# A change to a kernel

A Trainium2 kernel in raw Bass. Each change is traced through the code before it is run; then its result is given, and at the end why.

## The inputs

From the reference program:

~~~python
D_MODEL = 2048
BATCH = 1
SEQ = 256
DEPTH = 1
D_HGRN = D_MODEL // 2
HGRN_HEAD_DIM = 128
HGRN_HEADS = D_HGRN // HGRN_HEAD_DIM
D_CONV = D_MODEL - D_HGRN
D_MIX = D_HGRN + D_CONV
CONV_WIDTH = 3
CHUNK = 64
D_FF = -(-8 * D_MODEL // (3 * 256)) * 256
EPS = 1e-6
SPLIT_SIZES = (D_HGRN, D_HGRN, D_HGRN, D_HGRN, D_HGRN, D_CONV, D_CONV, D_CONV)
D_IN_PROJ = sum(SPLIT_SIZES)
SPLIT_OFFSETS = [int(o) for o in np.cumsum(SPLIT_SIZES)[:-1]]
N_HEADS_MLA = 8
Q_LORA_RANK = 512
KV_LORA_RANK = 512
QK_NOPE_DIM = 128
QK_ROPE_DIM = 64
QK_HEAD_DIM = QK_NOPE_DIM + QK_ROPE_DIM
V_HEAD_DIM = 128
MLA_WIDTH = N_HEADS_MLA * V_HEAD_DIM
N_HEADS_SB = 8
SB_HEAD_DIM = 128
SB_WIDTH = N_HEADS_SB * SB_HEAD_DIM
D_FF_2 = -(-8 * D_MODEL // (3 * 256)) * 256
D_IN = Q_LORA_RANK + KV_LORA_RANK + QK_ROPE_DIM + 3 * SB_WIDTH + 2 * D_MODEL
Q_BLOCK = 128
ROPE_THETA = 10000.0
_drawn_inputs = setup_inputs
def setup_inputs(seed=0):
    out = dict(first_inputs(seed))
    for name, value in second_inputs(seed + 1).items():
        if name != "x":
            out[name + "_2"] = value
    return out
def setup_inputs(seed=0):
    import zlib
    import numpy as np
    out = dict(_drawn_inputs(seed))
    spreads = {}
    factors = {'hgrn_norm_w': 6.934,
     'ffn_norm_w': 4.356,
     'final_norm_w': 2.677,
     'g_norm1_2': 7.138,
     'g_norm2_2': 4.209,
     'g_q_latent_2': 8.0,
     'g_kv_latent_2': 8.0,
     'g_q_head_2': 8.0,
     'g_k_head_2': 8.0}
    for name, (base, spread) in spreads.items():
        noise = np.random.default_rng([zlib.crc32(name.encode()), seed]).standard_normal(out[name].shape)
        drawn = base * np.exp(spread * noise) if base else spread * noise
        out[name] = __import__('jax').numpy.asarray(drawn.astype(out[name].dtype))
    for name, factor in factors.items():
        out[name] = (out[name] * factor).astype(out[name].dtype)
    return out
~~~

## The kernel

This version passes the check below. Parts that the changes do not touch are left out, as marked.

~~~python
import math
import concourse.bass as bass
from concourse import mybir
P = 128
T = 256
D = 2048
KT = D // P
FF = 5632
FC = FF // P // 2
HEADS = 8
EPS = 1e-6
NEG = -1.0e30
ALU = mybir.AluOpType
ACT = mybir.ActivationFunctionType
AX_X = mybir.AxisListType.X
F32 = mybir.dt.float32
F32R = mybir.dt.float32r
# ... lines 18 to 24 stand in the diff
        ("conv", 24), ("lb", 16), ("gql", 4), ("gkl", 4), ("gqn", 1), ("gkn", 1), ("gqp", 1), ("gqs", 1),
        ("gkp", 1), ("gks", 1), ("freq", 1), ("sgn", 1), ("eps", 1), ("eps2", 1), ("lnsc", 1), ("one", 1), ("zero", 1)]
CONSTS = ["ident", "ones", "trif", "trib", "strict", "sbm"]
PHASE1 = [("q6", 0), ("z", 0), ("v", 0), ("z", 1), ("q", 6), ("c", 0), ("z", 2), ("c", 1), ("b", 0), ("z", 3), ("v", 4), ("z", 4), ("c", 2), ("c", 3), ("z", 5), ("b", 2), ("g", 0), ("g", 2), ("z", 6), ("c", 4), ("c", 5), ("z", 7), ("b", 4), ("g", 4), ("g", 6), ("c", 6), ("c", 7), ("b", 6)]
EVLAG = 3
PELAG = 4
G, SPL, LA = 8, 5, 3
LA0 = 8 // G
ADA0 = 9
LEVELS = [64, 32, 16, 8, 4, 2, 1]
def offsets(parts):
    out, at = {}, 0
    for name, n in parts:
        out[name] = at
        at += n
    return out, at
COL, NCOL = offsets(COLS)
def weight_order():
    o = []
    def n(w, ns, ks):
        o.append((w, "n", list(ns), list(ks)))
    def k(w, ns, ks):
        o.append((w, "k", list(ns), list(ks)))
    Q, ZF, ZB, V, G, CB, CC, CH = (8 * i for i in range(8))
    a = range(16)
    for what, j in PHASE1:
        if what == "q6":
            k("w_in", range(Q, Q + 6), a)
        elif what == "q":
            n("w_in", [Q + j, Q + j + 1], a)
        elif what == "v":
            k("w_in", range(V + j, V + j + 4), a)
        elif what == "z":
            n("w_in", [ZF + j, ZB + j], a)
        elif what == "g":
            n("w_in", [G + j, G + j + 1], a)
        elif what == "c":
            n("w_in", [CC + j, CH + j], a)
        else:
            n("w_in", [CB + j, CB + j + 1], a)
    for half in (range(8, 16), range(0, 8)):
        for j in range(0, 16, 2):
            n("w_out", [j, j + 1], half)
    for c in range(2):
        for j in range(FC):
            n("w_gate_up", [FC * c + j, 2 * FC + FC * c + j], a)
        for j in range(0, 16, 2):
            n("w_down", [j, j + 1], range(FC * c, FC * c + FC))
    k("w_in2", range(0, 6), a)
    n("w_in2", [6, 7], a)
    n("w_in2", [8], a)
    SQ, SK, SV, GA, GB = 9, 17, 25, 33, 49
    def sb(hp):
        if hp % 2 == 0:
            k("w_in2", range(SV + 2 * hp, SV + 2 * hp + 4), a)
        for h in (2 * hp, 2 * hp + 1):
            n("w_in2", [SQ + h, SK + h], a)
    def mla(hp):
        n("w_uq", [2 * hp, 2 * hp + 1], range(4))
        n("w_uq", [8 + hp], range(4))
        n("w_ukv", [2 * hp, 2 * hp + 1], range(4))
        if hp % 2 == 0:
            k("w_ukv", range(8 + 2 * hp, 12 + 2 * hp), range(4))
    sb(0)
    for hp in range(4):
        mla(hp)
        if hp < 3:
            sb(hp + 1)
    for j in range(0, 16, 2):
        n("w_in2", [GA + j, GA + j + 1], a)
    for j in range(0, 16, 2):
        n("w_mla", [j, j + 1], range(8))
    for j in range(0, 16, 2):
        n("w_in2", [GB + j, GB + j + 1], a)
        n("w_sb", [j, j + 1], range(8))
    for j in range(0, 16, 2):
        n("w_out2", [j, j + 1], a)
    for c in range(2):
        if c == 0:
            k("w_ffn_in", [0, 2 * FC, 1, 2 * FC + 1, 2, 2 * FC + 2], a)
# ... lines 105 to 142 left out
class Buf:
    def __init__(self, ap):
        self.ap = ap
        self.free = []
        self.busy = False
    def take(self):
        assert not self.busy
        self.busy = True
        return list(self.free)
    def drop(self, *tokens):
        self.free = list(tokens)
        self.busy = False
class Ring:
    def __init__(self, bufs):
        self.bufs = bufs
        self.n = 0
    def ready(self):
        return not self.bufs[self.n % len(self.bufs)].busy
    def next(self):
        b = self.bufs[self.n % len(self.bufs)]
# ... lines 163 to 169 left out
def build(nc, io, names):
# ... lines 171 to 207 left out
        def get(self, cols, dt=F32, size=4):
            n = (cols * size + 31) // 32 * 32
            for s in self.spans:
                if s[0] + n <= s[1]:
                    s[0] += n
                    return sb(s[0] - n, cols, dt)
            raise AssertionError(("no room", self.spans, n))
    psum = [nc.psum_tensor(f"bank{i}", [P, 512], F32).__enter__()[:, :] for i in range(8)]
    M = Ring([Buf(psum[i]) for i in range(4)])
    S = [Buf(psum[4 + i]) for i in range(4)]
# ... lines 218 to 224 left out
    s_pe, s_act, s_dve, s_pool = sem("s_pe"), sem("s_act"), sem("s_dve"), sem("s_pool")
# ... lines 226 to 230 left out
    def dve(fn, *w, s=s_dve):
        return DV.put(fn, w, s)
# ... lines 233 to 235 left out
    def need_table(func):
        name = TABLES.get(func, table[0])
# ... lines 238 to 240 left out
    def af(out, in_, func, *w, scale=1.0, bias=None, accum=None, s=s_act):
        need_table(func)
        def go(e):
            kw = {}
            if bias is not None:
                kw["bias"] = bias
# ... lines 247 to 250 left out
    def tt(out, a, b, op, *w, s=s_dve):
        return dve(lambda e: e.tensor_tensor(out, a, b, op), *w, s=s)
    def stt(out, a, c, b, op0, op1, *w, s=s_dve):
        return dve(lambda e: e.scalar_tensor_tensor(out, a, c, b, op0, op1), *w, s=s)
    def tsc(out, a, c1, c2, op0, op1, *w):
        if op1 is None:
            return dve(lambda e: e.tensor_scalar(out, a, c1, None, op0), *w)
        return dve(lambda e: e.tensor_scalar(out, a, c1, c2, op0, op1), *w)
# ... lines 259 to 272 left out
    cact = sb(at["cact"], D)
    def col(name, j=0, n=1):
        return cols[:, COL[name] + j:COL[name] + j + n]
    XO, _ = offsets([("ada", 96), ("lb", 16), ("c1", 16), ("la", 16), ("t0", 16), ("cA", 16), ("cB", 16), ("wp", 16),
                     ("gqk", 1), ("sq", 1), ("sk", 1), ("mx", 8), ("sum", 8)])
    def cx(name, j=0, n=1):
        return colx[:, XO[name] + j:XO[name] + j + n]
# ... lines 280 to 282 left out
    X = sb(at["X"], KT * T)
# ... lines 284 to 302 left out
                                         raw_free[slot], s_raw[slot], 16), slot)
            raw_state["issued"] += 1
    def issue_first():
        for i in range(2):
            c = slice(1024 * i, 1024 * i + 1024)
            raw_tok[("w", 0, i)] = (load(10 + i, rawt[0][:, c], io["stream"][0][:, c]), 0)
        raw_state["issued"] = 1
    def raw_done(*tokens):
        raw_free[raw_state["done"] % RAW] = list(tokens)
        raw_state["done"] += 1
    spl_free = [[] for _ in range(SPL)]
    spl_tok = {}
    ada_tok = {}
    def ada_step(i):
        j = ada_order[i]
        t, slot = raw_tok[("a", i)]
        r = rawt[slot]
        assert cact_tok[0] is not None
        tok = dve(lambda e: e.tensor_tensor_reduce(
            out=r, in0=r, in1=cact, scale=1.0, scalar=col("b_ada", j), op0=ALU.mult, op1=ALU.add,
            accum_out=cx("ada", j)), t, cact_tok[0])
        ada_tok[j] = tok
        raw_done(tok)
    split_state = {"hi": 0, "lo": 0}
    cact_tok = [None]
    def raw_of(p):
        u, o = p * G // 16, p * G % 16
        t, slot = raw_tok[("w", 0, o // 8) if u == 0 else ("w", u)]
        return rawt[slot][:, o * P:(o + G) * P], t
    def split_hi(p):
        r, t = raw_of(p)
        spl_tok[p] = af(splt[p % SPL][:, 0:G * P], r, ACT.Copy, t, *spl_free[p % SPL], s=s_hi)
    def split_lo(p):
        r, t = raw_of(p)
        h, lo = splt[p % SPL][:, 0:G * P], splt[p % SPL][:, G * P:2 * G * P]
        spl_tok[p] = tt(lo, r, h.bitcast(F32), ALU.subtract, t, spl_tok[p], *spl_free[p % SPL], s=s_lo)
        if (p + 1) * G % 16 == 0:
            raw_done(spl_tok[p])
    active = []
    def spawn(g):
        active.append(g)
    def tick():
        for g in list(active):
            try:
                next(g)
            except StopIteration:
                active.remove(g)
    def take(buf):
        while buf.busy:
            yield
        return buf.take()
    def takes(ring):
        while not ring.ready():
            yield
        b = ring.next()
        return b, b.take()
    def lag():
        for _ in range(PELAG):
            yield
    def until(box, key):
        while key not in box:
            yield
        return box[key]
    done = {}
    plan = []
    def job(opnd, evac, banks=None, k0=0, mode="w"):
        g = groups[len(plan)]
        plan.append((g, opnd, evac, banks, k0, mode))
    def split_tile(src, opnd, j, *w, scale=None, bias=None, f32=None):
        hi, lo = opnd.hi[j], opnd.lo[j]
        if bias is not None:
            th = af(hi, src, ACT.Identity, *w, bias=bias)
            opnd.tok[j] = stt(lo, src, bias, hi.bitcast(F32), ALU.add, ALU.subtract, th, *w)
        elif scale is not None:
            th = af(hi, src, ACT.Copy, *w, scale=scale)
            opnd.tok[j] = stt(lo, src, scale, hi.bitcast(F32), ALU.mult, ALU.subtract, th, *w)
        else:
            th = af(hi, src, ACT.Copy, *w)
            opnd.tok[j] = tt(lo, src, hi.bitcast(F32), ALU.subtract, th, *w)
        return opnd.tok[j]
# ... lines 383 to 388 stand in the diff
            return mm(e, bank.ap[:, 0:T], cv["ones"], acc[:, T:2 * T], False, True)
        return pe(go, *w)
    arena = Arena([at["C"] + 32768, at["C"] + 45056], [at["X"], at["X"] + 16384],
                  [at["N"], at["N"] + 6144], [at["L"], nc.sbuf_usable_end], [at["trig"], at["trig"] + 4096])
    MIX = Operand(sb(at["C"], KT * T, F32R), sb(at["C"] + 16384, KT * T, F32R), KT)
    MIX_f0, MIX_f1 = sb(at["C"], KT * T), sb(at["C"] + 16384, KT * T)
    tmpN = Arena([at["N"], at["N"] + 6144])
    tmpL = Arena([at["L"], nc.sbuf_usable_end])
    R0 = tmpN.get(T)
    R1 = tmpN.get(T)
    tmps = Ring([Buf(tmpN.get(T)) for _ in range(3)])
    gub = Ring([Buf(tmpL.get(2 * T)) for _ in range(2)])
    sqr = Ring([Buf(tmpL.get(2 * T)) for _ in range(2)])
    acc0 = tmpL.get(2 * T)
    acc1 = tmpL.get(2 * T)
    slb = Ring([Buf(tmpL.get(T)) for _ in range(3)])
    qs = arena.get(8 * T)
    qs_tok = [None] * 8
    Vh = arena.get(2048)
    Vh_tok = [None, None]
    gz1 = Buf(arena.get(512))
    gz2 = Buf(arena.get(512))
    gLF = Buf(arena.get(512))
    gKK = Ring([Buf(arena.get(512)) for _ in range(2)])
    gT = Ring([Buf(arena.get(768)) for _ in range(2)])
    gKS = Ring([Buf(arena.get(256)) for _ in range(2)])
    gE = Ring([Buf(arena.get(512)) for _ in range(2)])
    gQK = Ring([Buf(arena.get(512)) for _ in range(2)])
    gST = Ring([Buf(arena.get(512)) for _ in range(1)])
    gO = Ring([Buf(arena.get(256)) for _ in range(2)])
    cU = Ring([Buf(arena.get(T + 2)) for _ in range(2)])
    cC = Ring([Buf(arena.get(T)) for _ in range(1)])
    cY = Ring([Buf(arena.get(T)) for _ in range(4)])
    mixt = Ring([Buf(arena.get(T)) for _ in range(1)])
    lvm = arena.get(8 * P, U8, 1)
    def vec(ap, off, dims):
        return bass.AP(tensor=ap.tensor, offset=ap.offset + off, ap=[list(ap.ap[0])] + [list(d) for d in dims])
    t_x = {}
    def startup():
        for i in range(4):
            t_x[i] = load(i, tiles(A_f1, 4 * i, 4), io["x"][:, 4 * i * T:(4 * i + 4) * T])
        t_cols = load(4, cols, io["cols"])
        t_con = load(5, consts, io["consts"])
        issue_first()
        issue_loads()
        done["cols"], done["consts"] = t_cols, t_con
        z = dve(lambda e: e.memset(cx("t0", 0, 1), 0.0))
        af(cx("t0", 1, 1), cx("t0", 0, 1), ACT.Exp, z)
        for p in range(8):
            b = sqr.next()
            w = b.take()
            a = af(b.ap, tiles(A_f1, 2 * p, 2), ACT.Square, t_x[p // 2], *w)
            if p == 0:
                accs = dve(lambda e, o=acc0, i=b.ap: e.tensor_copy(o, i), a)
            else:
                accs = tt(acc0, acc0, b.ap, ALU.add, a, accs)
            b.drop(accs)
# ... lines 446 to 452 stand in the diff
        pend = []
        def lower(j, b, th):
            A.tok[j] = tt(A.lo[j], b.ap, A.hi[j].bitcast(F32), ALU.subtract, th)
            b.drop(A.tok[j])
        for j in range(KT):
            b = tmps.next()
            w = b.take()
            m = stt(b.ap, tiles(A_f1, j), col("attn", j), R0, ALU.mult, ALU.mult, r, t_x[j // 4], *w)
            pend.append((j, b, af(A.hi[j], b.ap, ACT.Copy, m)))
            if j:
                lower(*pend.pop(0))
            if j == 1:
                for p in range(LA0):
                    split_hi(p)
                    split_lo(p)
            if j > 2:
                yield
        lower(*pend.pop(0))
    def others():
        t_lvm = load(6, Vh[:, 0:8 * P], io["lvm"], eng=AC)
        done["lvm"] = pool(lambda e: e.tensor_copy(lvm, Vh[:, 0:8 * P]), t_lvm)
        t_c = load(7, cact, io["c"].partition_broadcast(P), eng=AC)
        t_cols = done["cols"]
        yield
        lb = col("lb", 0, 16)
        e0 = tt(cx("t0", 0, 16), lb, lb, ALU.subtract, t_cols)
        e1 = af(cx("t0", 0, 16), cx("t0", 0, 16), ACT.Exp, e0)
        yield
        e2 = dve(lambda e: e.reciprocal(cx("c1", 0, 16), cx("t0", 0, 16)), e1)
        e3 = tt(cx("t0", 0, 16), cx("t0", 0, 16), cx("c1", 0, 16), ALU.mult, e2)
        yield
        e4 = tt(cx("lb", 0, 16), cx("t0", 0, 16), cx("t0", 0, 16), ALU.subtract, e3)
        yield
        e5 = af(cx("c1", 0, 16), cx("lb", 0, 16), ACT.Ln, e4, scale=-1.0, bias=col("one"))
        e6 = tsc(cx("la", 0, 16), cx("lb", 0, 16), 1e-19, None, ALU.max, None, e4)
        yield
        e7 = af(cx("la", 0, 16), cx("la", 0, 16), ACT.Ln, e6)
        e8 = tsc(cx("t0", 0, 16), cx("lb", 0, 16), 1e-19, NEG, ALU.is_lt, ALU.mult, e4)
        yield
        e9 = tt(cx("la", 0, 16), cx("la", 0, 16), cx("t0", 0, 16), ALU.add, e7, e8)
        done["lbc"] = (e5, e9)
        yield
        yield
        e = tt(cx("wp", 0, 16), col("fin", 0, 16), col("fin", 0, 16), ALU.mult)
        yield
# ... lines 498 to 503 stand in the diff
        def go(tok, banks):
            for i, b in enumerate(banks):
                t = af(tiles(qs, h0 + i), b.ap[:, 0:T], ACT.Silu, tok)
                qs_tok[h0 + i] = t
                b.drop(t)
            return
            yield
        return go
    def ev_q(h0):
        def go(tok, banks):
            t = af(tiles(qs, h0, 2), banks[0].ap, ACT.Silu, tok)
            banks[0].drop(t)
            qs_tok[h0] = qs_tok[h0 + 1] = t
            return
            yield
        return go
    def ev_v(dst, b, toks):
        def go(tok, banks):
            for i, bk in enumerate(banks):
                t = af(dst[:, i * 1024 + b * 512:i * 1024 + b * 512 + 512], bk.ap, ACT.Copy, tok, done["lvm"])
                bk.drop(t)
                toks[b] = t
                yield
        return go
    lock = Buf(None)
    def hgrn(h):
        def go(tok, banks):
            Z = banks[0]
            z = Z.ap
            w1 = yield from take(gz1)
            w2 = yield from take(gz2)
            a = af(gz1.ap, z, ACT.Abs, tok, *w1)
            t = af(gz2.ap, z, ACT.Exp, tok, *w2, scale=-1.0)
            a = af(gz1.ap, gz1.ap, ACT.Exp, a, scale=-1.0)
            a = af(gz1.ap, gz1.ap, ACT.Ln, a, bias=col("one"))
            yield
            wl = yield from take(gLF)
            KK, wk = yield from takes(gKK)
            p1 = stt(gLF.ap, z, 0.0, gz1.ap, ALU.min, ALU.subtract, a, *wl)
            p2 = stt(KK.ap, z, 0.0, gz1.ap, ALU.max, ALU.add, a, *wk)
            Z.drop(p2)
            w = pool(lambda e: e.tensor_scalar(gz2.ap, gz2.ap, 1e19, 0.0, ALU.min, ALU.max), t)
            yield
            e5, e9 = done["lbc"]
            for d in range(2):
                kk = af(KK.ap[:, d * T:d * T + T], KK.ap[:, d * T:d * T + T], ACT.Exp, p2, e5, scale=-1.0,
                        bias=cx("c1", 8 * d + h))
            for d in range(2):
                u = af(gz2.ap[:, d * T:d * T + T], gz2.ap[:, d * T:d * T + T], ACT.Ln, w,
                       scale=cx("lb", 8 * d + h), bias=col("one"))
            f = ptt(gLF.ap, gLF.ap, gz2.ap, ALU.add, p1, u)
            gz2.drop(f)
            for d in range(2):
                f2 = pool(lambda e, d=d: e.tensor_scalar(gLF.ap[:, d * T:d * T + T], gLF.ap[:, d * T:d * T + T],
                                                         1e30, cx("la", 8 * d + h), ALU.min, ALU.max), f, e9)
            yield
            KS, ws = yield from takes(gKS)
            ks = ptt(KS.ap, KK.ap[:, 0:T], KK.ap[:, T:2 * T], ALU.add, kk, *ws)
            for _ in range(5):
                yield
            ws = yield from take(S[0])
            def trs(e):
                for i in range(4):
                    x = tr(e, S[0].ap[:, i * P:(i + 1) * P], gLF.ap[:, i * P:(i + 1) * P], cv["ident"])
                return x
            t = pe(trs, f2, done["consts"], *ws)
            gLF.drop(t)
            yield from lag()
            c = af(gz1.ap, S[0].ap, ACT.Copy, t)
            yield
            yield
            def cum(e):
                for i in range(4):
                    src = gz1.ap[:, ((i + 2) % 4) * P:((i + 2) % 4) * P + P]
                    x = mm(e, S[0].ap[:, i * P:(i + 1) * P], src, cv["trib"] if i < 2 else cv["trif"], True, True)
                return x
            t = pe(cum, c)
            gz1.drop(t)
            yield from lag()
            Tb, wt = yield from takes(gT)
# ... lines 584 to 592 left out
    def levels(h, Tb, t_T, KK, t_K, KS, t_S):
# ... lines 594 to 598 left out
        def exponents(i):
            m = items[i]
            E[i], we = yield from takes(gE)
            o = E[i].ap
            if m == "cross":
                af(vec(o, 0, [[P, 2], [1, P]]), vec(B, 0, [[384, 2], [1, P]]), ACT.Exp, t_T, *we)
                af(o[:, T:T + P], B[:, T:T + P], ACT.Exp, t_T, *we, scale=-1.0, bias=B[:, T + P - 1:T + P])
                t_e[i] = af(o[:, T + P:2 * T], B[:, P:T], ACT.Exp, t_T, *we, scale=-1.0, bias=B[:, P:P + 1])
            else:
# ... lines 608 to 613 left out
                t_e[i] = af(o, o, ACT.Exp, d2)
                sc["T"] = d2
        def decayed(i):
            m = items[i]
            QK[i], wq = yield from takes(gQK)
# ... lines 619 to 654 left out
        def gather(i):
            if "ST" not in sc:
                sc["ST"], sc["w"] = yield from takes(gST)
# ... lines 658 to 702 left out
        sq, w = yield from takes(gO)
# ... lines 704 to 708 left out
        a, r = rstd(sq.ap, S[3].ap[:, T:2 * T], P, t2)
        yield
        y = stt(tiles(MIX_f1, h), S[3].ap[:, 0:T], col("hgrn", h), sq.ap, ALU.mult, ALU.mult, r)
# ... lines 712 to 714 left out
        b, w = yield from takes(mixt)
# ... lines 716 to 735 left out
    def ev_conv(j):
        def go(tok, banks):
            bk = banks[0]
            C, w = yield from takes(cC)
            a = af(C.ap, bk.ap[:, 0:T], ACT.Copy, tok, *w)
            U, w = yield from takes(cU)
            ws = []
            if ("edge", id(U)) not in done:
                done[("edge", id(U))] = 1
                for c in (0, T + 1):
                    ws.append(dve(lambda e, c=c: e.memset(U.ap[:, c:c + 1], 0.0)))
            yield
            m = tt(U.ap[:, 1:T + 1], C.ap, bk.ap[:, T:2 * T], ALU.mult, a, *w)
            bk.drop(m)
            C.drop(m)
            Y, w = yield from takes(cY)
            yield
            x = tsc(Y.ap, U.ap[:, 0:T], col("conv", j), None, ALU.mult, None, m, *ws, *w)
            x = stt(Y.ap, U.ap[:, 1:T + 1], col("conv", 8 + j), Y.ap, ALU.mult, ALU.add, x)
            yield
            x = stt(Y.ap, U.ap[:, 2:T + 2], col("conv", 16 + j), Y.ap, ALU.mult, ALU.add, x)
            U.drop(x)
            done[("Y", j)] = (Y, x)
        return go
    def ev_convb(j):
        def go(tok, banks):
            bk = banks[0]
            for i in range(2):
                Y, x = yield from until(done, ("Y", j + i))
                m = tt(Y.ap, Y.ap, bk.ap[:, i * T:i * T + T], ALU.mult, x, tok)
                if i == 1:
                    bk.drop(m)
                yield
                Y.drop(split_tile(Y.ap, MIX, 8 + j + i, m))
        return go
    xr = {}
    def ev_out_a(j):
        def go(tok, banks):
            if j == 0:
                pass
            while "xr" not in done:
                yield
            t = tt(tiles(A_f0, j, 2), banks[0].ap, tiles(A_f1, j, 2), ALU.add, tok, done["xr"][j // 4],
                   done["w_in_end"])
            banks[0].drop(t)
            done[("XA", j)] = t
            return
            yield
        return go
    def reload_x():
        end = done["w_in_end"]
        done["xr"] = [load(8 + i, tiles(A_f1, 4 * i, 4), io["x"][:, 4 * i * T:(4 * i + 4) * T], end, eng=AC)
                      for i in range(4)]
    state = {"X": [None] * KT}
    def square_acc(j, tok, which, scale_cols=None):
        acc = (acc0, acc1)[which]
        b, w = yield from takes(sqr)
        if scale_cols is None:
            a = af(b.ap, tiles(X, j, 2), ACT.Square, tok, *w)
        else:
            for i in range(2):
                a = af(b.ap[:, i * T:i * T + T], tiles(X, j + i), ACT.Square, tok, *w, scale=scale_cols(j + i))
        yield
        if j == 0:
            t = pool(lambda e: e.tensor_copy(acc, b.ap), a, *state.get(("accfree", which), []))
        elif j < 14:
            t = ptt(acc, acc, b.ap, ALU.add, a, state[("acc", which)])
        else:
            t = tt(acc, acc, b.ap, ALU.add, a, state[("acc", which)])
        b.drop(t)
        state[("acc", which)] = t
    def ev_out_b(j):
        def go(tok, banks):
            x = tt(tiles(X, j, 2), banks[0].ap, tiles(A_f0, j, 2), ALU.add, tok, done[("XA", j)])
            banks[0].drop(x)
            state["X"][j] = state["X"][j + 1] = x
            yield
            for i in range(2):
                split_tile(tiles(X, j + i), A, j + i, x, scale=col("ffn", j + i))
                if i == 0:
                    yield
            yield from square_acc(j, x, 0)
            if j == 14:
                yield
                yield
                yield from norm_r(0, R0, D, "R0")
        return go
    def norm_r(which, out, dim, key, lag=1):
# ... lines 824 to 834 stand in the diff
                gens = [gu_one(i, post, opnd, tok, banks[2 * i].ap[:, 0:T], banks[2 * i + 1].ap[:, 0:T],
                               [banks[2 * i], banks[2 * i + 1]]) for i in range(3)]
                for g in gens:
                    yield from g
            else:
                yield from gu_one(j, post, opnd, tok, banks[0].ap[:, 0:T], banks[0].ap[:, T:2 * T], [banks[0]])
        return go
    def gu_one(j, post, opnd, tok, g, u, banks):
        s, w = yield from takes(slb)
        if post:
            r = yield from until(done, "R0")
            G, wg = yield from takes(gub)
            m = tt(G.ap.rearrange("p (a t) -> p a t", a=2), banks[0].ap.rearrange("p (a t) -> p a t", a=2),
                   vec(R0, 0, [[0, 2], [1, T]]), ALU.mult, tok, r, *wg)
            state["rfree"] = [m]
            banks[0].drop(m)
            a = af(s.ap, G.ap[:, 0:T], ACT.Silu, m, *w)
            yield
            c = tt(s.ap, s.ap, G.ap[:, T:2 * T], ALU.mult, a)
            G.drop(c)
        else:
            a = af(s.ap, g, ACT.Silu, tok, *w)
            yield
            c = tt(s.ap, s.ap, u, ALU.mult, a)
            for b in banks:
                b.drop(c)
        yield
        s.drop(split_tile(s.ap, opnd, j, c, *state.get("cfree", [])))
    def ev_down(j, c, gate, after):
        def go(tok, banks):
            if gate is None:
                x = tt(tiles(X, j, 2), banks[0].ap, tiles(X, j, 2), ALU.add, tok, state["X"][j])
            else:
                for i in range(2):
                    x = stt(tiles(X, j + i), banks[0].ap[:, i * T:i * T + T], cx("ada", gate + j + i),
                            tiles(X, j + i), ALU.mult, ALU.add, tok, state["X"][j + i], *adas(gate + j, 2))
            banks[0].drop(x)
            state["X"][j] = state["X"][j + 1] = x
            yield
            if c == 1:
                yield from after(j, x)
        return go
    def adas(j, n):
        return [ada_tok[i] for i in range(j, j + n)]
    def between(j, x):
        yield from square_acc(j, x, 1, lambda t: cx("wp", t))
        if j < 14:
            yield from square_acc(j, x, 0)
            return
# ... lines 884 to 891 stand in the diff
        yield from square_acc(j, x, 0)
        yield
        yield from norm_r(0, R0, D, "R1")
        yield
        r = done["R1"]
        for j2 in range(KT):
            t = stt(tiles(X, j2), tiles(X, j2), col("fin", j2), R0, ALU.mult, ALU.mult, r, *[A.tok[j2]])
            state["X"][j2] = t
            yield
        state["rfree"] = [t]
        done["x1"] = t
    def make_h(cname, sh, R, *w):
        w = [x for y in w for x in (y if isinstance(y, list) else [y])]
        pend = []
        for j in range(KT):
            b = tmps.next()
            wt = b.take()
            m = stt(b.ap, tiles(X, j), cx(cname, j), R, ALU.mult, ALU.mult, *w, *wt, state["X"][j], *state["afree"])
            hi = af(A.hi[j], b.ap, ACT.Identity, m, *state["afree"], bias=cx("ada", sh + j))
            pend.append((j, b, m, hi))
            if len(pend) > 1:
                fin_h(pend.pop(0), sh)
            if j > 2 and j % 2:
                yield
        fin_h(pend.pop(0), sh)
    def fin_h(p, sh):
        j, b, m, hi = p
        A.tok[j] = stt(A.lo[j], b.ap, cx("ada", sh + j), A.hi[j].bitcast(F32), ALU.add, ALU.subtract, hi, m)
        b.drop(A.tok[j])
    ar2 = Arena([at["C"], nc.sbuf_usable_end], [at["cact"], at["cact"] + 8192])
    YA = Operand(ar2.get(8 * T, F32R), ar2.get(8 * T, F32R), 8)
    YB = Operand(ar2.get(8 * T, F32R), ar2.get(8 * T, F32R), 8)
    lat_at = ar2.spans[0][0]
    LAT = Operand(ar2.get(8 * T, F32R), ar2.get(8 * T, F32R), 8)
    GA = sb(lat_at, 16 * T)
    MRG = Operand(sb(at["C"], 16 * T, F32R), sb(lat_at, 16 * T, F32R), 16)
    MRG.hi = [t for t in MRG.hi]
    Vm = ar2.get(1024)
    Vs = ar2.get(1024)
    RL = ar2.get(512)
    rlc = cx("sum", 6, 2)
    kR = ar2.get(T)
    sqk = ar2.get(T)
    arN = Arena([at["N"], at["N"] + 6144])
    bQN = Buf(arN.get(512))
    bKN = Buf(arN.get(512))
    bPR = Buf(ar2.get(256))
    bQP = Buf(ar2.get(256))
    bSQ = Ring([Buf(ar2.get(512))])
    bRK = Buf(arN.get(512))
    bP = Buf(ar2.get(384))
    bq = Ring([Buf(ar2.get(512)) for _ in range(1)])
    bL = Ring([Buf(ar2.get(384)) for _ in range(1)])
    bN = Ring([Buf(ar2.get(384)) for _ in range(1)])
    bA = Ring([Buf(ar2.get(384)) for _ in range(1)])
    g2a = Ring([Buf(None) for _ in range(2)])
    g2m = Ring([Buf(None) for _ in range(2)])
    def rope_tables():
        pi_ = tmpL.get(T, I32)
        pf, ang, nn, r = (tmpL.get(T) for i in range(4))
        w = done["mixfree"]
        t_p = load(0, pi_, io["pos"].partition_broadcast(P), w, eng=AC)
        a = dve(lambda e: e.tensor_copy(pf, pi_), t_p)
        a = tsc(ang, pf, col("freq"), None, ALU.mult, None, a)
        a = tsc(nn, ang, 1.0 / (2 * math.pi), 12582912.0, ALU.mult, ALU.add, a)
        a = tsc(nn, nn, 12582912.0, None, ALU.subtract, None, a)
        yield
        c1 = 6.28125
        c2 = 0.0019350051879882812
        c3 = 2 * math.pi - c1 - c2
        a = stt(r, nn, -c1, ang, ALU.mult, ALU.add, a)
        a = stt(r, nn, -c2, r, ALU.mult, ALU.add, a)
        a = stt(r, nn, -c3, r, ALU.mult, ALU.add, a)
        yield
        PIc = 3.1415925
        a = tsc(r, r, PIc, -PIc, ALU.min, ALU.max, a)
        s = af(ang, r, ACT.Sin, a)
        b = tsc(nn, r, math.pi / 2, -2 * math.pi, ALU.is_gt, ALU.mult, a)
        b = stt(nn, r, math.pi / 2, nn, ALU.add, ALU.add, b)
        b = tsc(nn, nn, PIc, -PIc, ALU.min, ALU.max, b)
# ... lines 972 to 974 left out
        for C_, S_, g0, g1 in ((COSQ, SINQ, "gqp", "gqs"), (COSK, SINK, "gkp", "gks")):
            tsc(C_, pf, col(g0), None, ALU.mult, None, c)
            t = tsc(S_, ang, col("sgn"), col(g1), ALU.mult, ALU.mult, s)
        done["rope"] = t
        tt(cx("gqk"), col("gqn"), col("gkn"), ALU.mult)
        done["ropefree"] = t
    def casts():
        dve(lambda e: e.tensor_copy(identb, cv["ident"]), done["consts"])
        a = tsc(maska, cv["trib"], -NEG, NEG, ALU.mult, ALU.add)
        b = tsc(maskt, cv["trib"], -NEG, None, ALU.mult, None)
        done["bf"] = b
    lat_parts = {0: [], 1: []}
    def ev_lat(which, j0):
        def go(tok, banks):
# ... lines 989 to 994 left out
            for i0 in range(0, len(views), step):
                part = []
                for i in range(i0, i0 + step):
                    n = j0 + i
                    b, w = yield from takes(tmps2)
                    a = af(b.ap[:, 0:T], views[i], ACT.Square, tok, *w)
                    a = af(LAT.hi[4 * which + n], views[i], ACT.Copy, tok, scale=col(g, n))
                    part.append((i, n, b))
                for i, n, b in part:
                    hi, lo = LAT.hi[4 * which + n], LAT.lo[4 * which + n]
                    t = stt(lo, views[i], col(g, n), hi.bitcast(F32), ALU.mult, ALU.subtract, a)
                    LAT.tok[4 * which + n] = t
                banks[i0 if step == 1 else 0].drop(t)
                for i, n, b in part:
# ... lines 1009 to 1012 left out
                    else:
                        t = tt(acc, acc, sq, ALU.add, a, state[("lacc", which)])
                    b.drop(t)
                    state[("lacc", which)] = t
                yield
            if j0 + len(views) == 4:
                yield
                w = yield from take(S[3])
                p = pe(lambda e: mm(e, S[3].ap[:, 0:T], cv["ones"], acc, True, True), state[("lacc", which)], *w)
                accb.drop(p)
                yield
                a, r = rstd(RL[:, which * T:which * T + T], S[3].ap[:, 0:T], 512, p)
# ... lines 1025 to 1039 left out
    acc_l = [bN.bufs[0], bA.bufs[0]]
    tmps2 = Ring([bL.bufs[0], bq.bufs[0]])
# ... lines 1042 to 1049 left out
    def rope(dst, x, swapped, C_, S_, *w):
        a = tt(x, x, C_, ALU.mult, *w)
        b = tt(swapped, swapped, S_, ALU.mult, *w)
        return tt(dst, x, swapped, ALU.add, a, b)
# ... lines 1054 to 1079 left out
    def ev_qp(hp):
        def go(tok, banks):
# ... lines 1082 to 1087 left out
            SQ, w = yield from takes(bSQ)
# ... lines 1089 to 1092 left out
            for i in range(2):
                a = ptt(SQ.ap[64 * i:64 * i + 64, i * T:i * T + T], SQ.ap[64 * i:64 * i + 64, i * T:i * T + T],
                        bQP.ap[64 * i:64 * i + 64, :], ALU.add, a, b)
# ... lines 1096 to 1108 left out
            a, r = rstd(SQ.ap, S[3].ap, 192, t, lnscale=col("lnsc"))
            S[3].drop(a)
            yield
            q = stt(bQN.ap, bQN.ap, cx("gqk"), SQ.ap, ALU.mult, ALU.mult, r)
# ... lines 1113 to 1118 left out
    def ev_kn(hp):
        def go(tok, banks):
# ... lines 1121 to 1127 left out
            SQ, w = yield from takes(bSQ)
            a = af(SQ.ap, bKN.ap, ACT.Square, m, *w)
            yield
            for i in range(2):
                a = ptt(SQ.ap[0:64, i * T:i * T + T], SQ.ap[0:64, i * T:i * T + T], sqk[0:64, :], ALU.add, a,
# ... lines 1133 to 1145 left out
            a, r = rstd(bRK.ap, S[3].ap, 192, t, *w)
# ... lines 1147 to 1151 left out
    def mla(h, hp, i, t_k, t_rk):
# ... lines 1153 to 1169 left out
        for c, n in ((0, P), (1, T)):
            mx = dve(lambda e, c=c, n=n: e.tensor_tensor_reduce(
                out=p[:, c * P:c * P + n], in0=bk.ap[:, c * P:c * P + n], in1=rk[:, 0:n], scale=1.0,
                scalar=-3.0e38, op0=ALU.mult, op1=ALU.max, accum_out=cx("mx", c)), t, t_rk, *w)
        ng = tsc(cx("mx", 2, 2), cx("mx", 0, 2), -1.0, None, ALU.mult, None, mx)
        yield
        for c, n in ((0, P), (1, T)):
            a = af(p[:, c * P:c * P + n], p[:, c * P:c * P + n], ACT.Exp, ng, mx, bias=cx("mx", 2 + c),
                   accum=cx("sum", c))
        yield
        rv = dve(lambda e: e.reciprocal(cx("sum", 2, 2), cx("sum", 0, 2)), a)
        for c, n in ((0, P), (1, T)):
            m = tsc(p[:, c * P:c * P + n], p[:, c * P:c * P + n], cx("sum", 2 + c), None, ALU.mult, None, rv)
# ... lines 1183 to 1232 left out
    def ev_sb(h):
        def go(tok, banks):
            bk = banks[0]
            QK, w = yield from takes(bq)
# ... lines 1237 to 1252 left out
            L, w = yield from takes(bL)
            a = af(L.ap, z, ACT.Abs, t, *w)
            a = af(L.ap, L.ap, ACT.Exp, a, scale=-1.0)
            a = af(L.ap, L.ap, ACT.Ln, a, bias=col("one"))
            yield
            yield
            N, wn = yield from takes(bN)
            A_, wa = yield from takes(bA)
            n1 = stt(N.ap, z, 0.0, L.ap, ALU.max, ALU.add, a, *wn)
            l1 = stt(A_.ap, z, 0.0, L.ap, ALU.min, ALU.subtract, a, *wa)
# ... lines 1263 to 1281 left out
            a = af(A_.ap, A_.ap, ACT.Exp, d)
# ... lines 1283 to 1319 left out
    def ev_gb(j):
        def go(tok, banks):
            if g2a.bufs[0].ap is None:
                for h in range(8):
                    yield from until(done, ("yb", h))
                g2a.bufs[0].ap, g2a.bufs[1].ap = bQN.ap, bKN.ap
                for b, o in zip(g2a.bufs, (bQN, bKN)):
                    b.free = o.free
            G, w = yield from takes(g2a)
# ... lines 1329 to 1332 left out
    def ev_sbp(j):
        def go(tok, banks):
# ... lines 1335 to 1338 left out
            m = tt(G.ap, G.ap, tiles(GA, j, 2), ALU.add, m, done[("ma", j)])
# ... lines 1340 to 1344 left out
    def ev_out2(j):
        def go(tok, banks):
            yield from until(done, "x1")
            for i in range(2):
                x = stt(tiles(X, j + i), banks[0].ap[:, i * T:i * T + T], cx("ada", 32 + j + i), tiles(X, j + i),
                        ALU.mult, ALU.add, tok, state["X"][j + i], *adas(32 + j, 2))
            banks[0].drop(x)
            state["X"][j] = state["X"][j + 1] = x
            yield
            yield from square_acc(j, x, 0)
            if j == 14:
                yield from norm_r(0, R0, D, "R2")
                c = stt(cx("cB", 0, 16), cx("ada", 64, 16), 1.0, col("g2", 0, 16), ALU.add, ALU.mult, *adas(64, 16))
                yield from make_h("cB", 48, R0, done["R2"], c, adas(48, 16))
# ... lines 1359 to 1440 left out
    def at_end(n, tok):
# ... lines 1442 to 1448 left out
        if n == n_wout - 1:
            state["cfree"] = [tok]
            done["mixfree"] = tok
        if n in (n_c[0] - 1, n_c[1] - 1):
            state["cfree"] = [tok]
        if n == n_gu1[1] - 1:
            state["afree"] = [tok]
# ... lines 1456 to 1459 left out
        if n == n_gl - 1:
            state["afree"] = [tok]
        if n == n_out2 - 1:
            state["cfree"] = [tok]
        if n == n_c2[0] - 1:
            state["cfree"] = [tok]
# ... lines 1466 to 1472 left out
    def next_banks(n):
        g, opnd, evac, banks, k0, mode = plan[n]
        m = [M.bufs[(M.n + i) % 4] for i in range(3)]
# ... lines 1476 to 1565 left out
    state["rfree"] = []
    state["afree"] = []
# ... lines 1568 to 1635 left out
def kernel(**inputs):
# ... lines 1637 to 1646 left out
    ada = np.asarray(inputs["w_ada_2"])[0].T.reshape(96, P, D)
# ... lines 1648 to 1659 left out
    parts = {"attn": cols(inputs["attn_norm_w"]), "ffn": cols(inputs["ffn_norm_w"]),
             "fin": cols(inputs["final_norm_w"]), "g1": cols(inputs["g_norm1_2"]), "g2": cols(inputs["g_norm2_2"]),
# ... lines 1662 to 1665 left out
             "gkp": rot(gk), "gks": swapped(gk), "freq": freq, "sgn": sgn, "eps": one * np.float32(EPS),
             "eps2": one * np.float32(EPS * EPS),
# ... lines 1668 to 1681 left out
    io = {k[3:]: nc.dram_tensor(k, a.shape, mybir.dt.from_np(a.dtype), kind="ExternalInput").ap()
          for k, a in arrays.items()}
    io["out"] = nc.dram_tensor("out", (P, KT * T), F32, kind="ExternalOutput").ap()
# ... lines 1685 to 1687 left out
    return np.ascontiguousarray(got.reshape(P, KT, T).transpose(2, 1, 0)).reshape(1, T, D)
~~~

## The check

Each version is built for the chip and then run in the instruction-level simulator with its race detector on. The run must end, and the outputs must be finite and agree with the reference within bounds. A version can fail by a data race, a semaphore race, a deadlock, NaN or inf, wrong values, a read of memory that it has not written, or a refusal by the build. The simulator fills memory that was never written with NaN and refuses most reads of bytes that still belong to an earlier tile.

## Change 1, to the kernel above

~~~diff
--- before.py
+++ after.py
@@ -18,7 +18,7 @@
 BF16 = mybir.dt.bfloat16
 U8 = mybir.dt.uint8
 I32 = mybir.dt.int32
-TABLES = {ACT.Exp: "exp_and_others", ACT.Ln: "natural_log",
+TABLES = {ACT.Exp: "natural_log_exp_and_others", ACT.Ln: "natural_log_exp_and_others",
           ACT.Silu: "silu_and_others", ACT.Sin: "silu_and_others", ACT.Sigmoid: "sigmoid_and_others"}
 ADA = [("sc1", 16, 32), ("sh1", 0, 16), ("gt1", 32, 48), ("sh2", 48, 64), ("sc2", 64, 80), ("gt2", 80, 96)]
 COLS = [("attn", 16), ("ffn", 16), ("fin", 16), ("g1", 16), ("g2", 16), ("b_ada", 96), ("hgrn", 8),
@@ -383,6 +383,12 @@
     def rstd(out, ss, dim, *w, lnscale=None, bias=None):
         a = af(out, ss, ACT.Ln, *w, scale=1.0 / dim, bias=col("eps") if bias is None else bias)
         return a, af(out, out, ACT.Exp, a, scale=-0.5, bias=lnscale)
+    def rstd_d(out, ss, t, y, u, *w, eps="eps"):
+        a, r = rstd(y, ss, D, t, *w, bias=col(eps))
+        b = tsc(u, ss, 1.0 / D, col(eps), ALU.mult, ALU.add, a)
+        x = stt(out, y, -0.5, y, ALU.mult, ALU.mult, r, *w)
+        x = tt(out, out, u, ALU.mult, x, b)
+        return b, stt(out, out, 1.5, y, ALU.add, ALU.mult, x)
     def sums(dst, acc, bank, *w):
         def go(e):
             mm(e, bank.ap[:, 0:T], cv["ones"], acc[:, 0:T], True, False)
@@ -446,7 +452,9 @@
         accs = tt(acc0[:, 0:T], acc0[:, 0:T], acc0[:, T:2 * T], ALU.add, accs)
         w = S[3].take()
         t = pe(lambda e: mm(e, S[3].ap[:, 0:T], cv["ones"], acc0[:, 0:T], True, True), accs, t_con, *w)
-        a, r = rstd(R0, S[3].ap[:, 0:T], D, t, t_cols)
+        b, b2 = tmps.bufs[1:3]
+        a, r = rstd_d(R0, S[3].ap[:, 0:T], t, b.ap, b2.ap, t_cols)
+        b.free = b2.free = [r]
         S[3].drop(a)
         return r
     def norm_x(r):
@@ -498,6 +506,13 @@
         e = af(cx("wp", 0, 16), cx("wp", 0, 16), ACT.Ln, e, bias=col("eps"))
         e = af(cx("wp", 0, 16), cx("wp", 0, 16), ACT.Exp, e, scale=0.5)
         yield
+        v, r = cx("t0", 0, 16), cx("cA", 0, 16)
+        e1 = dve(lambda e_: e_.reciprocal(r, cx("wp", 0, 16)), e)
+        e = tt(v, col("fin", 0, 16), col("fin", 0, 16), ALU.mult)
+        e = tsc(v, v, EPS, None, ALU.add, None, e)
+        e = tt(v, v, r, ALU.mult, e, e1)
+        e = tt(v, v, cx("wp", 0, 16), ALU.add, e)
+        e = tsc(cx("wp", 0, 16), v, 0.5, None, ALU.mult, None, e)
         cact_tok[0] = af(cact, cact, ACT.Silu, t_c)
         casts()
     def ev_silu_q(h0, n):
@@ -824,11 +839,13 @@
         w = yield from take(S[3])
         t = sums(None, (acc0, acc1)[which], S[3], state[("acc", which)], *w)
         state[("accfree", which)] = [t]
-        a, r = rstd(out, S[3].ap[:, 0:T], dim, t, *state.get("rfree", []))
+        y, wy = yield from takes(tmps)
+        u, wu = yield from takes(tmps)
+        a, r = rstd_d(out, S[3].ap[:, 0:T], t, y.ap, u.ap, *wy, *wu, *state.get("rfree", []))
         S[3].drop(a)
+        y.drop(r)
+        u.drop(r)
         done[key] = r
-        return
-        yield
     def ev_gu(j, post, opnd):
         def go(tok, banks):
             if len(banks) == 6:
@@ -884,8 +901,12 @@
         w = yield from take(S[3])
         t = sums(None, acc1, S[3], state[("acc", 1)], *w)
         state[("accfree", 1)] = [t]
-        a, m = rstd(R1, S[3].ap[:, 0:T], D, t, bias=col("eps2"))
+        y, wy = yield from takes(tmps)
+        u, wu = yield from takes(tmps)
+        a, m = rstd_d(R1, S[3].ap[:, 0:T], t, y.ap, u.ap, *wy, *wu, eps="eps2")
         S[3].drop(a)
+        y.drop(m)
+        u.drop(m)
         c = stt(cx("cA", 0, 16), cx("ada", 16, 16), 1.0, col("g1", 0, 16), ALU.add, ALU.mult, *adas(16, 16))
         c = tt(cx("cA", 0, 16), cx("cA", 0, 16), col("fin", 0, 16), ALU.mult, c)
         yield from make_h("cA", 0, R1, m, c, adas(0, 16))
~~~

### Trace

**Step 1. The hunks.**
- H1: `TABLES` maps `Exp` and `Ln` to one set name. No buffers.
- H2: new `rstd_d(out, ss, t, y, u, *w, eps)`: two ACT instructions, four DVE instructions, reading a PSUM bank.
- H3: `startup` calls it with out=R0, ss=S[3], y and u in `tmps.bufs[1:3]`.
- H4: `others` refines `wp`, using `t0` and `cA` columns as scratch, six DVE instructions.
- H5: `norm_r` takes two `tmps` buffers, calls `rstd_d`, drops them.
- H6: `between` does the same for R1 with `eps2`.

**Step 2. H1, is the set legal and complete?** `need_table` looks up `TABLES.get(func, table[0])`; its remaining lines are left out. The Trainium skill's ScalarE page names `natural_log_exp_and_others` as holding both exp and ln, and says cheap functions (copy, identity, abs) stand in every set. Functions absent from `TABLES` keep the current set. Square is not named on that list explicitly, but it was already run under whatever set was current. Nothing printed speaks against the name.

**Step 3. H2, arithmetic.** `rstd(y, ss, D, ...)` gives y = (ss/D + eps)^-0.5. `tsc(u, ss, 1.0 / D, col(eps), mult, add)` gives u = ss/D + eps. `stt(out, y, -0.5, y, mult, mult)` gives -0.5y². Times u gives -0.5y²u. Last, (out + 1.5)·y. That is y(1.5 − 0.5uy²), the Newton step for u^-0.5, with the same fixed point. At y exact the factor is 1. Values hold.

**Step 4. H2, waits.** Ln waits t and *w. Exp waits Ln. `tsc` waits a, so it starts after Ln has read the bank: ACT and DVE do not touch S[3] together, which the PSUM page makes a collision matter. Does `tsc` need *w for writing u? It waits a, which waited *w, so yes transitively. The first `stt` waits r (Exp) and *w. The `tt` waits x and b. The last `stt` waits x. Every read-after-write on DVE has a token, which the VectorE page requires on one engine. The returned b is the later of the two bank readers, so `S[3].drop(a)` covers both.

**Step 5. H2, operands.** `tsc` has one PSUM tensor input, an immediate and a [P,1] pointer, the same mix as the pool line `1e30, cx("la", ...)`. The `stt` inputs are SBUF, all from partition 0, so the different-quadrant hazard does not arise. `tt(out, out, u)` is in place, same shape T=256. Legal. `col("eps2")` is an existing column loaded with `cols`.

**Step 6. H3, by hand.** The ring has n=0. `bufs[1]` and `bufs[2]` are never taken before: nothing earlier in `startup` uses `tmps` (squares use `sqr`). `b.free = b2.free = [r]`, and `busy` stays False. `norm_x` then calls `next()`: trip 0 takes buf 0 with no wait, trip 1 takes buf 1 with [r], trip 2 buf 2 with [r]. Its first `stt` waits r anyway. `b` no longer names the `sqr` buffer, which had been dropped in the loop. t_cols reaches Ln, and `tsc` follows Ln, so `col("eps")` is written before it is read. After 16 trips n=16.

**Step 7. H4.** `r = cA` is written by reciprocal after e (the ACT Exp producing wp). `v = t0` is overwritten by `tt(v, fin, fin)` without a token on e9, which reads t0. Is that a write-after-read fault? Both are on DVE, but the reciprocal in between waits for the ACT chain, whose Ln waits for the DVE write of wp issued after e9. e7 writes `la`, not t0. So the earlier reader is ahead. The last t0 writer is e8, also DVE, already waited for by e9. Then v = fin² + EPS, times 1/wp with waits e and e1, plus wp, halved: Heron's step for sqrt(fin² + eps). wp is at least about 1e-3, so the reciprocal is finite. The lambda uses `e_`, so `e` is not shadowed.

**Step 8. H4, consumers of wp.** `square_acc(j, x, 1, lambda t: cx("wp", t))` reads wp on ACT as scale and waits `tok`=x, a DVE `s_dve` token from `ev_down`. The writer moved from ACT to DVE. The `tsc` on wp is much earlier on the same semaphore, so x's count includes it. Covered. `cA` is rewritten in `between` by DVE, whose readers follow with tokens; scratch use ended long before.

**Step 9. H5 and H6, ring positions.** Norm R0: n=16, so y=1, u=2; n=18. `between`: y=0, u=1; n=20. `make_h` uses n=20 (buf 2) to n=35; buf 0 on the second trip waits the dropped m. n=36. Norm "R1": y=0, u=1. n=38, R2: y=2, u=0. Could `make_h`'s unconditional `b.take()` assert? y and u are dropped with no yield after the second take, and `make_h` itself holds at most two of three, with one held across a yield. In the printed code no other generator takes `tmps` at the same moment. No endless `takes` either.

**Step 10. Who else owns those bytes?** `arN` lies on the same 6144 bytes: bQN over R0 and R1, bKN over tmps 0 and 1, bRK from tmps 2 onward. Norm "R1" now writes tmps 0 and 1 after `make_h`, hence possibly after w_in2 matmuls have begun. Could bKN's first write overtake? `ev_kn` belongs to `w_ukv`, placed after all latents and `sb(0)`. Its first writing line is left out. If DVE writes it after waiting for `tok`, the `w_ukv` matmul, that wait carries the later DVE tokens of the matmul's operands and so covers the final `stt`. If ACT writes it, ACT has by then waited on many later DVE tokens, such as `d` in `ev_sb`; the exact ones are partly unseen. The R0 read in the `j2` loop comes later still and shares bytes with bQN, so a hold there was already needed. No printed line breaks the order.

**Step 11. R2 on reused bytes.** y=tmps 2 lies in bRK, u=tmps 0 in bKN (then a `g2a` buffer). Ln waits `sums`, which follows squares of X, which follow `w_out2` matmuls over all 16 MRG tiles, which follow the `ev_sbp` reads of G. `mla`'s read of bRK is older. Ordered.

**Step 12. R0 and R1 writes.** `out` is now written by DVE. Readers of R0 are DVE `stt`/`tt`; `rfree` is among *w. R1 has no earlier use in block one. Readers wait `done[key]`, r or m, now the final DVE token. Space is unchanged.

**Step 13. Weighing.** No certain fault was found. The riskiest new access is norm "R1" writing tmps 0 and 1 beside bKN; the waits of `sb(0)` ahead of `ev_kn` and the wait for the `w_ukv` matmul likely close it, with the small doubt of unseen lines. Second is the set name in H1. The forecast is that the version passes.

Verdict before the run: it passes the check (chance of passing: 84 in 100).

### Result

The version passed the check.

## Why change 1 passed

A near version failed with a data race:

~~~text
PsumBankConflict: PSUM bank conflict (core 0): Activation READ(bank7) and the earlier DVE READ(bank7) both use PSUM bank 7, partitions 0-31, and nothing orders them: the earlier instruction is DVE instruction #11 and engine Activation is only synchronized with DVE instructions through #10.
[cut]
~~~

From that version to this one:

~~~diff
--- before.py
+++ after.py
@@ -385,9 +385,9 @@
         return a, af(out, out, ACT.Exp, a, scale=-0.5, bias=lnscale)
     def rstd_d(out, ss, t, y, u, *w, eps="eps"):
-        b = tsc(u, ss, 1.0 / D, col(eps), ALU.mult, ALU.add, t)
-        a, r = rstd(y, ss, D, t, bias=col(eps))
+        a, r = rstd(y, ss, D, t, *w, bias=col(eps))
+        b = tsc(u, ss, 1.0 / D, col(eps), ALU.mult, ALU.add, a)
         x = stt(out, y, -0.5, y, ALU.mult, ALU.mult, r, *w)
         x = tt(out, out, u, ALU.mult, x, b)
-        return [a, b], stt(out, out, 1.5, y, ALU.add, ALU.mult, x)
+        return b, stt(out, out, 1.5, y, ALU.add, ALU.mult, x)
     def sums(dst, acc, bank, *w):
         def go(e):
@@ -456,5 +456,5 @@
         a, r = rstd_d(R0, S[3].ap[:, 0:T], t, b.ap, b2.ap, t_cols)
         b.free = b2.free = [r]
-        S[3].drop(*a)
+        S[3].drop(a)
         return r
     def norm_x(r):
@@ -843,5 +843,5 @@
         u, wu = yield from takes(tmps)
         a, r = rstd_d(out, S[3].ap[:, 0:T], t, y.ap, u.ap, *wy, *wu, *state.get("rfree", []))
-        S[3].drop(*a)
+        S[3].drop(a)
         y.drop(r)
         u.drop(r)
@@ -905,5 +905,5 @@
         u, wu = yield from takes(tmps)
         a, m = rstd_d(R1, S[3].ap[:, 0:T], t, y.ap, u.ap, *wy, *wu, eps="eps2")
-        S[3].drop(*a)
+        S[3].drop(a)
         y.drop(m)
         u.drop(m)
~~~

The likeliest break is the bank that `ss` points at. Its callers pass `rstd_d` the bank `S[3]`, which is `psum[4 + 3]`, bank 7, and `rstd_d` gives it two readers on two engines: Ln on ACT and the new `tsc` on DVE.

In this version `b = tsc(u, ss, 1.0 / D, col(eps), ALU.mult, ALU.add, a)` waits for `a`, the Ln's own token. The reads come one after the other, and the returned `b` makes `S[3].drop(a)` cover both.

The near version had that `tsc` wait only for `t`, the matmul, as Ln did. The message names that kind of pair: an Activation read and a DVE read of bank 7, with Activation synchronized only through DVE #10. Counting `startup` from 1 (one memset, one copy, seven adds, the add of the halves) makes 10, so #11 is very likely this `tsc`; the matmul's wait carries #10 to ACT and no further.

The rule is in the message and also in the PSUM skill page: two engines in one bank and quadrant collide, reads against reads included, with wrong data. The chip was not run.

The same diff gives Ln the `*w` waits, which guard `y` and, through `a`, `u`, and carry `t_cols`. The message says nothing of those.

The trace in hindsight. Step 4 decided it: "`tsc` waits a, so it starts after Ln has read the bank" is exactly the order that the near version lacked, and the step also saw that `*w` reaches `u` through `a`. The ring positions in step 9 recount correctly: 16, 18, 20, 36, 38.

Step 2 rested on unseen lines of `need_table`, step 10 on the unseen first write of `bKN`, and its remark that "a hold there was already needed" is an inference. The pass settles for the simulator that the set name builds, that no race on those bytes was reported, and that the values agree. Step 13 ranked the `bKN` overlap as riskiest, for its unseen lines; the near run failed instead at the bank 7 reads, which printed lines order in this version.

To carry over. When a change adds a second engine's read of a PSUM bank and quadrant, check that one reader's waits cover the other reader and not only the matmul, and that what is used to drop the bank covers both.
